# A change to a kernel

A Trainium2 kernel in raw Bass. Each change is traced through the code before it is run; then its result is given, and at the end why.

## The inputs

From the reference program:

~~~python
D_MODEL = 1024
BATCH = 1
SEQ = 256
DEPTH = 2
HEAD_DIM = 64
ROPE_THETA = 10000.0
EPS = 1e-6
Q_BLOCK = 128
A_HEADS = 4
MOBA_BLOCK = 256
MOBA_TOPK = 3
B_HEADS = 8
B_KV_HEADS = 2
WINDOW = 128
C_HEADS = 4
C_HALF = HEAD_DIM // 2
N_BRANCH = 3
D_FF = 2816
CONV_W = 3
A_W = A_HEADS * HEAD_DIM
B_QW = B_HEADS * HEAD_DIM
B_KVW = B_KV_HEADS * HEAD_DIM
C_W = C_HEADS * HEAD_DIM
IN_SIZES = (A_W, A_W, A_W, B_QW, B_KVW, B_KVW, C_W, C_W, C_W, N_BRANCH * D_MODEL)
IN_COLS = sum(IN_SIZES)
SPLIT_POINTS = tuple(np.cumsum(IN_SIZES)[:-1].tolist())
DEPTH_2 = 4
N_MIXERS = 3
RET_HEADS = 4
RET_DK = D_MODEL // RET_HEADS
RET_DV = 2 * RET_DK
RET_CHUNK = 128
GN_EPS = 1e-5
LRU_WIDTH = (5 * D_MODEL) // 4
LRU_BLOCKS = 10
LRU_BLOCK_DIM = LRU_WIDTH // LRU_BLOCKS
CONV_WIDTH = 4
LRU_C = 8.0
MLA_HEADS = 8
MLA_NOPE = 128
MLA_ROPE = 64
MLA_V = 128
MLA_Q_RANK = 384
MLA_KV_RANK = 256
ATTN_BLOCK = 128
D_FF_2 = 4 * D_MODEL
ROPE_BASE = 10000.0
LN_EPS = 1e-5
RMS_EPS = 1e-6
def setup_inputs(seed=0):
    out = dict(first_inputs(seed))
    for name, value in second_inputs(seed + 1).items():
        if name != "x":
            out[name + "_2"] = value
    return out
def setup_inputs(seed=0):
    import zlib
    import numpy as np
    out = dict(_drawn_inputs(seed))
    spreads = {}
    factors = {'qn_a': 8.0,
     'kn_a': 8.0,
     'qn_b': 8.0,
     'kn_b': 8.0,
     'sinks': 7.847,
     'qn_c': 4.759,
     'kn_c': 4.295,
     'subln': 4.365,
     'mlp_norm': 3.463,
     'conv_b': 5.791,
     'ret_gn_g_2': 8.0,
     'lru_conv_b_2': 8.0,
     'lru_b_a_2': 8.0,
     'lru_b_x_2': 8.0,
     'mla_q_norm_2': 8.0,
     'mla_kv_norm_2': 8.0,
     'mla_w_uq_2': 3.663}
    for name, (base, spread) in spreads.items():
        noise = np.random.default_rng([zlib.crc32(name.encode()), seed]).standard_normal(out[name].shape)
        drawn = base * np.exp(spread * noise) if base else spread * noise
        out[name] = __import__('jax').numpy.asarray(drawn.astype(out[name].dtype))
    for name, factor in factors.items():
        out[name] = (out[name] * factor).astype(out[name].dtype)
    return out
~~~

## The kernel

This version passes the check below. Parts that the changes do not touch are left out, as marked.

~~~python
from contextlib import ExitStack
import numpy as np
import concourse.bass as bass
from concourse import mybir
ALU = mybir.AluOpType
ACT = mybir.ActivationFunctionType
F32 = mybir.dt.float32
F32R = mybir.dt.float32r
I32 = mybir.dt.int32
AX = mybir.AxisListType.X
P = 128
S = 256
TT = S // P
D = 1024
DT = D // P
DEPTH = 2
ROWS_DMAS = 5 * DEPTH
HD = 64
EPS = 1e-6
LN_EPS = 1e-5
ALPHA = (2.0 * 4) ** 0.25
A_H, B_H, B_KV, C_H = 4, 8, 2, 4
# ... lines 23 to 39 left out
NBANK, NSUM = 8, 4
# ... lines 41 to 45 left out
C_SS64 = C_CC64 + TT * HD
C_CC32 = C_SS64 + TT * HD
# ... lines 48 to 60 left out
def shape_constants():
# ... lines 62 to 69 left out
    for dim, cc, ss in ((HD, C_CC64, C_SS64), (32, C_CC32, C_SS32)):
# ... lines 71 to 99 left out
class Ring:
# ... lines 101 to 104 left out
    def use(self, width, key=None, at=0):
        if key is not None:
            self.left[key] = [u for r, u in self.latest.items() if r >= width]
        self.width, self.at = width, at
# ... lines 109 to 119 left out
def plan():
    slots, banks, tabs, his = Ring(NSLOT), Ring(NBANK), Ring(1), Ring(1)
    banks.use(NSUM)
# ... lines 123 to 134 left out
    def head(name, weights, ns, out, keys, dmas=1):
        rows(name, 0)
        slot(weights, ns, dmas=dmas)
# ... lines 138 to 140 left out
    for L in range(DEPTH):
        head(f"n1{L}", f"w_in{L}", PAIRS[0], f"qkv{L}", [(6, tt) for tt in range(TT)])
        banks.use(NBANK)
# ... lines 144 to 151 left out
        bank(f"qk{L}", range(7))
        if L == 0:
            bank("par", [0])
        gate([3])
        bank(f"s{L}", range(4))
        gate([4, 5])
        bank(f"s{L}", range(4, 8))
        bank(f"pt{L}", range(4))
        bank(f"y{L}", [0])
        gate([6, 7])
        bank(f"s{L}", range(8, 12))
        bank(f"pt{L}", range(4, 8))
        bank(f"y{L}", [1])
        gate([8, 9])
        bank(f"s{L}", range(12, 16))
        bank(f"pt{L}", range(8, 12))
        bank(f"y{L}", [2])
        bank(f"s{L}", range(16, 20))
        gate([10])
        bank(f"pt{L}", [12, 13])
        bank(f"yt{L}", range(3), True)
        bank(f"y{L}", [3])
        gate([11])
        bank(f"pt{L}", [14, 15])
        bank(f"y{L}", [4])
        banks.use(NSUM, f"att{L}")
        slot(f"w_p{L}", [0])
        bank(f"m{L}", range(4))
        slot(f"w_p{L}", [1, 2])
        bank(f"m{L}", [4, 5])
        bank(f"yt{L}", [3], True)
        slot(f"w_p{L}", [3])
        bank(f"m{L}", [6, 8, 7, 9, 10, 11])
        for f in range(4):
            his.take(f"merged{L}", f)
        slot(f"w_out{L}", range(4))
        head(f"n2{L}", f"up{L}", [(0, i) for i in range(2)], f"uph{L}", range(TT), 2)
        bank(f"up{L}", [(0, 0)])
        his.take(f"hidb{L}", 0)
        for n in range(1, 11):
            slot(f"up{L}", [(n, 0), (n, 1)])
            bank(f"up{L}", [(n, 0)])
            if n == 1:
                bank(f"up{L}", [(0, 1)])
            bank(f"up{L}", [(n, 1)])
            if n < 9:
                slot(f"down{L}", [n])
            his.take(f"hidb{L}", n)
        slot(f"down{L}", range(9, 12))
    def mlp(n):
        head(f"ln{2 * n}", f"w1_{n}", range(2), f"w1h_{n}", range(TT))
        bank(f"w1_{n}", [0])
        his.take(f"hid{n}", 0)
        for s in range(2, 16):
            slot(f"w1_{n}", [s])
            bank(f"w1_{n}", [(s, j) for j in range(2)])
            if s == 2:
                bank(f"w1_{n}", [1])
            if s < 15:
                slot(f"w2_{n}", [s - 1])
        for s in range(1, 16):
            his.take(f"hid{n}", s)
        slot(f"w2_{n}", range(14, 17))
# ... lines 215 to 221 stand in the diff
            slot(k + "w", [c])
            bank(k + "w", [c])
        for c in (10, 12, 14):
            slot(k + "w", [c, c + 1])
            bank(k + "w", [(c, tt) for tt in range(TT)])
        tabs.take(k + "decay", 0, weight=16)
        bank(k + "s", range(4))
# ... lines 229 to 236 stand in the diff
        bank(k + "t", range(2, 8), True)
        slot(k + "wo", range(8))
    def layer_norm(n):
        tabs.take("ln", n, weight=32)
    retention(0)
    layer_norm(0)
    mlp(0)
    layer_norm(1)
    head("ln1", "lw", range(2), "lwh", range(TT))
    banks.use(NBANK)
    slot("lw", [2])
    bank("lw", [2, 0, 1])
    for c in (3, 4):
        slot("lw", [c])
        bank("lw", [c])
    tabs.take("lg", 0, weight=32)
    slot("lw", [5])
    bank("lw", [5])
    bank("lg", range(6))
    slot("lw", [6])
    bank("lw", [6])
    bank("lg", range(6, 10))
    banks.use(NSUM, "lru", 1)
    for c in range(7, 10):
        slot("lw", [c])
        bank("lw", [c])
    for g in range(3):
        his.take("lru", g)
    slot("lwo", range(5))
    layer_norm(2)
    mlp(1)
    layer_norm(3)
    rows("ln3", 0)
    slot("mw", [0, 1])
    bank("mw", [0])
    rows("ln3", 1)
    bank("mw", [1])
    banks.use(NBANK)
    slot("mw", [2], dmas=2)
    bank("mw", [2])
    bank("mc", [0, 1])
    bank("mk", [0])
    for f in range(5):
        his.take("mc", f)
    for i in range(4):
        slot("muq", [i], 3 * 2 * (NOPE + ROPE), dmas=4)
        bank("mq", ([0, 4], [1], [2, 5], [3])[i])
        if i == 0:
            bank("mc", [2])
    slot("mukv", range(2))
    bank("mkv", range(4))
    bank("ms", range(8))
    bank("mkv", [4, 6])
    bank("mp", range(4))
    bank("mkv", [5, 7])
    bank("my", range(2))
    bank("mp", range(4, 8))
    banks.use(NSUM, "mla")
    bank("mt", range(2), True)
    bank("my", range(2, 4))
    bank("mt", range(2, 4), True)
    slot("mwo", range(4))
    layer_norm(4)
# ... lines 300 to 306 left out
def build(nc, I, out):
    slots, banks, tabs, his = plan()
    with ExitStack() as ctx:
# ... lines 310 to 319 left out
        xn = sb("xn", TT, D)
# ... lines 321 to 331 left out
        bank = [ctx.enter_context(nc.psum_tensor(f"bank{r}", [P, 512], F32)) for r in range(NSUM)]
# ... lines 333 to 349 left out
        mt1 = area(0, 4, 512)
# ... lines 351 to 358 left out
        y1 = xn
# ... lines 360 to 363 left out
        cgv = area(0, 4, 2, S)
        sgl = area(2048, 4, S)
        hq = area(4096, 3, 2, S)
# ... lines 367 to 395 left out
        yT1 = parts(1, 0, 1, 2048, DT, S)
# ... lines 397 to 410 left out
        bank_full = [sem(f"bank_full{r}") for r in range(NBANK)]
        bank_read = [sem(f"bank_read{r}") for r in range(NBANK)]
        names = ("ident_loaded loaded gain_loaded pos_loaded x_loaded0 x_loaded1 rows_loaded grows_loaded tok_loaded zeroed angles_ready softplus_in softplus_exp lam_in lam_exp "
                 "x_squared var_ready std_ready xn_ready qk_squared qk_var qk_std c_scaled roped_ab roped_c "
                 "scores_max probs diff_ready yc_var yc_std yc_ready branches_added merge_added merged acc_full x_ready x_halves "
                 "conv_scaled silu_done hid_ready hid_used relu_done rot_out gn_var gn_std ro_gated "
                 "ry_ready lru_nl lru_gelu lru_exp lru_ratio lru_root lru_product lru_y mcT_ready ckv_squared ckv_var ckv_std cn_ready "
                 "mla_max mla_probs tab_full tab_free hi_out product_ready ln_mean ln_std ln_scaled trig_ready out_ready stored").split()
        V = {n: sem(n) for n in names}
# ... lines 420 to 422 left out
        class Splitter:
# ... lines 424 to 431 left out
            def through(self, u):
                self.upto(u.seq)
# ... lines 434 to 436 left out
        def _(sp):
# ... lines 438 to 463 left out
            for L in range(DEPTH):
# ... lines 465 to 496 left out
                put(slots[f"w_p{L}", 0], rows(of("w_pa"), 0))
                put(slots[f"w_p{L}", 1], rows(of("w_pb"), 0))
                put(slots[f"w_p{L}", 2], rows(of("w_pb"), 256))
                put(slots[f"w_p{L}", 3], rows(of("w_pc"), 0))
                for c in range(4):
                    put(slots[f"w_out{L}", c], rows(of("w_out"), c * 256))
# ... lines 503 to 607 left out
        def _(pe):
# ... lines 609 to 773 left out
            def down(name, s, hid0):
                pe.wait_ge(V["hid_ready"], hid0 + s)
                accumulate(slots[name, s], hidden(s), False, V["hid_used"])
# ... lines 777 to 787 left out
            pe.sem_inc(V["hid_used"], 1)
# ... lines 789 to 815 left out
            for L in range(DEPTH):
# ... lines 817 to 844 left out
                def probs(g, js, first, between=None):
# ... lines 846 to 857 left out
                    for j in range(nh):
                        in_sbuf(f"pt{L}", [js[j]])
                        for tt in range(TT):
                            if g == 0:
                                c = V1A + j * HD
                            elif g < 3:
                                c = V1B + (j % 2) * HD
                            else:
                                c = V1C + ((g - 3) * 2 + j) * HD
                            weighted(o[:, (tt * nh + j) * HD:(tt * nh + j + 1) * HD], pt1[:, g % 2, j, :],
                                     lambda k, c=c: v1[:, k, c:c + HD], tt,
# ... lines 869 to 895 left out
                def y_turned():
                    in_sbuf(f"y{L}", range(3))
                    for i in range(3):
                        transposes(banks[f"yt{L}", i], y1, 2 * i)
# ... lines 900 to 902 left out
                def merged(b, f):
                    ks = ((0, 1), (2, 3, 4, 5), (6, 7))[b]
                    o, end = open_bank(banks[f"m{L}", 4 * b + f])
                    for j in range(2):
                        for k in ks:
                            w, c = tall(slots[f"w_p{L}", k // 2].r), (2 * f + j) * P
                            product(o[:, j * S:(j + 1) * S], lambda i: w[i][:, k % 2, c:c + P],
                                    lambda i: yT1[i][:, k, :], k == ks[0], k == ks[-1],
                                    end if (j, k) == (1, ks[-1]) else None)
                in_sbuf(f"yt{L}", [0])
                arrived(slots[f"w_p{L}", 0])
                for f in range(4):
                    merged(0, f)
                freed(slots[f"w_p{L}", 0])
                in_sbuf(f"yt{L}", [1, 2])
                for c in (1, 2):
                    arrived(slots[f"w_p{L}", c])
# ... lines 920 to 922 left out
                transposes(banks[f"yt{L}", 3], y1, 6)
                merged(1, 2)
                in_sbuf(f"yt{L}", [3])
                arrived(slots[f"w_p{L}", 3])
                merged(2, 0)
                merged(1, 3)
                for c in (1, 2):
                    freed(slots[f"w_p{L}", c])
                for f in range(1, 4):
                    merged(2, f)
                freed(slots[f"w_p{L}", 3])
                sum_banks_left(f"att{L}")
                turned = rms_turned(f"n2{L}", 2 * L + 1)
                project(f"w_out{L}", 4, mrgs, lambda c: pe.wait_ge(V["merged"], L * 4 + (c + 1)), turned)
# ... lines 937 to 1144 left out
        def col(a, n=1):
            return stat[:, a:a + n]
# ... lines 1147 to 1153 left out
        Y_SSQ, Y_VAR, Y_STD, Y_R = 280, 288, 296, 304
# ... lines 1155 to 1161 left out
        def sm(g, k, tt=None, j=None):
# ... lines 1163 to 1198 left out
        def _(act):
# ... lines 1200 to 1208 left out
            for r in range(NBANK):
# ... lines 1210 to 1255 left out
            for L in range(DEPTH):
# ... lines 1257 to 1286 left out
                                last = A(o[:, tt, at:at + n], bank[u.r][:, c0:c0 + n], ACT.Copy)
                            last.then_inc(bank_read[u.r], 1)
                def gate(n):
                    u = banks[f"g{L}", n]
                    full(act, u)
                    copy(gat[:, 2 * n:2 * n + 2, :], bank[u.r][:, :].rearrange("p (a s) -> p a s", s=S), u,
                         func=ACT.Tanh, scale=0.5)
                def turned(js, g):
                    for i, j in enumerate(js):
                        u = banks[f"pt{L}", j]
                        full(act, u)
                        copy(pt1[:, g % 2, i, :], bank[u.r][:, 0:MAP], u)
                def gate_split(n):
                    weights.through(slots[f"w_in{L}", 9 + n])
                gate_split(3)
                gate(0)
                gate_split(4)
                gate(1)
                gate_split(5)
                gate(2)
                for i in range(0, 7, 2):
                    u = banks[f"qk{L}", i]
                    n = 2 if i < 6 else 1
                    full(act, u)
                    copy(qkT[:, 2 * i:2 * i + n, :], bank[u.r][:, 0:n * S].rearrange("p (a s) -> p a s", s=S), u)
                gate_split(6)
                gate(3)
                def softmax(g):
                    exps("scores_max", "probs", g, L * 5 + (g + 1), (HD if g < 3 else 32) ** -0.5, sc1,
                         g in (1, 2))
                gate_split(7)
                softmax(0)
                act.wait_ge(V["lam_in"], L + 1)
                A(col(LAM_E, 2), col(LAM, 2), ACT.Exp).then_inc(V["lam_exp"], 1)
                gate(4)
                gate_split(8)
                gate(5)
                turned((0, 1, 2, 3), 0)
                gate_split(9)
                softmax(1)
                gate(6)
                gate_split(10)
                gate(7)
                turned((4, 5, 6, 7), 1)
                gate_split(11)
                softmax(2)
                gate(8)
                weights.through(slots[f"w_p{L}", 0])
                gate(9)
                turned((8, 9, 10, 11), 2)
                softmax(3)
                weights.through(slots[f"w_p{L}", 1])
                gate(10)
                turned((12, 13), 3)
                softmax(4)
                for i in range(3):
                    hi_part(f"yt{L}", i, yT1)
                gate(11)
                turned((14, 15), 4)
                weights.through(slots[f"w_p{L}", 2])
                act.wait_ge(V["yc_var"], L + 1)
                A(col(Y_STD, 8), col(Y_VAR, 8), ACT.Sqrt).then_inc(V["yc_std"], 1)
                weights.through(slots[f"w_p{L}", 3])
                weights.through(slots[f"w_out{L}", 0])
# ... lines 1351 to 1356 stand in the diff
                for c in range(3):
                    weights.ahead(slots[f"w_out{L}", c])
                rms_norm(f"n2{L}", 2 * L + 1)
                weights.ahead(slots[f"w_out{L}", 3])
                back_copies(f"uph{L}", range(2))
                def step(s, n):
                    for gv in range(2):
                        weights.ahead(slots[f"up{L}", (s, gv)])
                        u = banks[f"up{L}", (s, gv)]
                        full(act, u)
                        for j in range(2):
                            f = gv * FFT + 2 * s + j
                            i = A(cgv[:, 2 * (s % 2) + j, gv, :], bank[u.r][:, j * S:(j + 1) * S], ACT.Identity,
                                  scale=par[:, L, PF_CW + 4 * FFT + f:PF_CW + 4 * FFT + f + 1], bias=par[:, L, PF_CB + f:PF_CB + f + 1])
                        i.then_inc(V["conv_scaled"], 1)
                        if gv:
                            evacuated(act, banks[f"up{L}", (s, 0)])
                            A(sgl[:, 2 * (s % 2):2 * (s % 2) + 2, :], cgv[:, 2 * (s % 2):2 * (s % 2) + 2, 0, :],
                              ACT.Silu).then_inc(V["silu_done"], 1)
                    if 0 < s < 9:
                        weights.ahead(slots[f"down{L}", s])
                    act.wait_ge(V["product_ready"], n + 1)
                    A(hid[0][:, s % 3, :, :], hq[:, s % 3, :, :], ACT.Copy).then_inc(V["hi_out"], 1)
                for s in range(11):
                    step(s, L * 11 + s)
                for s in (9, 10):
                    weights.ahead(slots[f"down{L}", s])
            def copies(name, k, dst, func=ACT.Copy):
                u = banks[name, k]
                full(act, u)
                copy(dst, bank[u.r][:, :].rearrange("p (a s) -> p a s", s=dst.shape[-1]), u, func=func)
            def layer_norm(n, last=False):
                roots_next()
                for tt in range(TT):
                    act.wait_ge(V["ln_mean"], 2 * n + tt + 1)
                    A(lnsq, xn[:, tt, :], ACT.Square, bias=col(LNEG + tt), accum_out=col(LSSQ + tt))
                    act.drain()
                    A(col(LSTD + tt), col(LSSQ + tt), ACT.Sqrt, scale=1.0 / D, bias=col(LEPS)).then_inc(V["ln_std"], 1)
                    if not last:
                        hi_rows(f"ln{n}", tt)
            def mlp(n):
                w1, w2 = f"w1_{n}", f"w2_{n}"
                def step(s, n):
                    weights.ahead(slots[w1, s])
                    if s < 2:
                        u = banks[w1, s]
                        full(act, u)
                        copy(hq[:, s % 3, :, :], bank[u.r][:, :].rearrange("p (a s) -> p a s", s=S), u, func=ACT.Relu)
                    if s > 1:
                        weights.ahead(slots[w2, s - 1])
                    if s > 2:
                        act.wait_ge(V["hid_used"], 1 + 16 + 13 * (n // 16) + s - 2)
                    act.wait_ge(V["product_ready"], 22 + n + 1)
                    A(hid[0][:, s % 3, :, :], hq[:, s % 3, :, :], ACT.Copy).then_inc(V["hi_out"], 1)
                back_copies(f"w1h_{n}", range(2))
                for s in range(16):
                    step(s, 16 * n + s)
                weights.ahead(slots[w2, 15])
            def project(name, n):
                for c in range(n - 1):
                    weights.ahead(slots[name, c])
            def retention(n):
                k = f"r{n}"
                def values(c):
# ... lines 1421 to 1601 left out
        def _(dve):
            T, TS, TTO = nc.vector.tensor_copy, nc.vector.tensor_scalar, nc.vector.tensor_tensor
            STT, RED = nc.vector.scalar_tensor_tensor, nc.vector.tensor_reduce
            def d():
                dve.drain()
# ... lines 1607 to 1611 left out
            def lo_part(name, k, o):
                u = banks[name, k]
                dve.wait_ge(V["hi_out"], his[name, k].uses + 1)
                k = k if isinstance(k, int) else k[1]
                TTO(o[1][:, 2 * k:2 * k + 2, :], bank[u.r][:, :].rearrange("p (a s) -> p a s", s=S),
                    f32(o[0][:, 2 * k:2 * k + 2, :]), ALU.subtract).then_inc(bank_read[u.r], 1)
# ... lines 1618 to 1635 left out
            def rstd(ssq, var, std, r, n, denom, eps, ready, rooted, count):
                TS(col(var, n), col(ssq, n), 1.0 / denom, eps, ALU.mult, ALU.add).then_inc(V[ready], 1)
# ... lines 1638 to 1640 left out
            def rms_norm(name, n):
                half = n % 2 * D
                for tt in range(TT):
# ... lines 1644 to 1647 left out
                    TS(col(N_VAR + tt), col(N_SSQ + tt), 1.0 / D, EPS, ALU.mult, ALU.add).then_inc(V["var_ready"], 1)
# ... lines 1649 to 1665 left out
            def masked_max(name, ms, sc, g, mask, scale, maxed, sink=None):
# ... lines 1667 to 1671 left out
                RED(sm(g, 0, 0), sc[:, g % 2, :, 0:P], AX, ALU.max)
                RED(sm(g, 0, 1), sc[:, g % 2, :, P:MAP], AX, ALU.max)
                d()
                if sink is None:
                    TS(sm(g, 1), sm(g, 0), -scale, None, ALU.mult).then_inc(V[maxed], 1)
                else:
                    TS(sm(g, 0), sm(g, 0), scale, None, ALU.mult)
# ... lines 1679 to 1682 left out
                    TS(sm(g, 1), sm(g, 0), -1.0, None, ALU.mult)
# ... lines 1684 to 1686 left out
            def lo_hidden(h, r):
                dve.wait_ge(V["hi_out"], h.uses + 1)
                TTO(hid[1][:, r, :, :], hq[:, r, :, :], f32(hid[0][:, r, :, :]), ALU.subtract)\
                    .then_inc(V["hid_ready"], 1)
            def angles(s):
# ... lines 1692 to 1697 left out
                if s == 1:
                    d()
                    TS(ang[:, 0:2, :], posf.rearrange("p (o s) -> p o s", o=1).to_broadcast([P, 2, S]),
                       con[:, C_INV:C_INV + 1], None, ALU.mult)
                    for i in (2, 3):
                        TS(ang[:, i, :], posf, con[:, C_INV + i - 1:C_INV + i], None, ALU.mult)
                if s == 2:
                    d()
                    TS(even, ang[:, 0:4:2, :], float(1 / (2 * np.pi)), 0.25, ALU.mult, ALU.add)
                    TS(odd, ang[:, 1:4:2, :], float(1 / (2 * np.pi)), 0.0, ALU.mult, ALU.add)
                if s in (3, 4):
                    d()
                    TS(rows, rows, turn if s == 3 else -turn, None, ALU.add)
# ... lines 1711 to 1714 left out
                if s == 8:
                    d()
                    TS(ang[:, 0:4:2, :], ang[:, 0:4:2, :], float(np.pi / 2), None, ALU.add)
                if s == 9:
                    d()
                    TS(rows, ang, 3.1415925, -3.1415925, ALU.min, ALU.max).then_inc(V["angles_ready"], 1)
            d()
            for L in range(DEPTH):
# ... lines 1723 to 1726 left out
                def heads(k, h0, nh, n, sq):
                    dve.wait_ge(V["qk_squared"], L * 3 + (k + 1))
                    for tt in range(TT):
                        RED(per_head(K_SSQ, h0, nh)[:, tt, :], sq[:, tt, :].rearrange("p (h n) -> p h n", n=n), AX,
                            ALU.add)
                    d()
                    TS(per_head(K_VAR, h0, nh), per_head(K_SSQ, h0, nh), 1.0 / n, EPS, ALU.mult, ALU.add)\
# ... lines 1734 to 1737 left out
                def gate_split(n):
                    weights.through(slots[f"w_in{L}", 9 + n])
                for i, c in enumerate(c for pair in PAIRS for c in pair):
# ... lines 1741 to 1747 left out
                    if i == 4:
                        heads(1, 0, 8, HD, tmab[0][:, :, 0:512])
                        scaled_heads(TTO, QA1, 0, 8, HD)
                    if i == 5:
                        d()
                        gained_heads(TTO, QA1, HD, ((T_QA, 4), (T_KA, 4)))
                    if i == 6:
                        d()
                        turned_heads(TTO, QA1, 8, HD, C_CC64, C_SS64, tmab)
                        d()
                        TTO(qkr[:, :, 0:512], tmab[0][:, :, 0:512], tmab[1][:, :, 0:512], ALU.add)
                    if i == 7:
                        heads(2, 8, 10, HD, sqb)
                        scaled_heads(TTO, QB1, 8, 10, HD)
                    if i == 8:
                        d()
                        gained_heads(TTO, QB1, HD, ((T_QB, 8), (T_KB, 2)))
                gate_split(3)
                d()
                turned_heads(TTO, QB1, 10, HD, C_CC64, C_SS64, tmab)
                d()
                for g in range(2):
                    o = qkr[:, :, 512:1024].rearrange("p t (j g n) -> p t j g n", g=2, n=HD)[:, :, :, g, :]
                    a, b = (tm[:, :, g * 256:(g + 1) * 256].rearrange("p t (j n) -> p t j n", n=HD)
# ... lines 1772 to 1784 left out
                def scores(g):
                    sink = (tokc[:, T_SINK:T_SINK + 8].rearrange("p (v g c) -> p g c v", v=2, g=2)[:, g - 1, :, :]
                            if g in (1, 2) else None)
                    masked_max(f"s{L}", range(4 * g, 4 * g + 4), sc1, g, band if g in (1, 2) else causal,
                               (HD if g < 3 else 32) ** -0.5, "scores_max", sink)
                def divisors(g):
# ... lines 1791 to 1796 left out
                    if g >= 3:
                        r = sm(g, 5).rearrange("p (h c) -> p h c", c=2)[:, :, 0]
                        TTO(r, sm(g, 2).rearrange("p (h c) -> p h c", c=2)[:, :, 0],
                            sm(g, 4).rearrange("p (h c) -> p h c", c=2)[:, :, 1], ALU.mult)
                        d()
                        TS(r, r, col(NLAM), None, ALU.mult)
                        d()
                        for tt in range(TT):
                            c0, c1 = tt * P, (2 * tt + 1) * P
                            for j in range(2):
                                p0, p1 = sc1[:, g % 2, 2 * j, c0:c1], sc1[:, g % 2, 2 * j + 1, c0:c1]
                                last = STT(out=p0, in0=p1, scalar=sm(g, 5, tt, 2 * j), in1=p0, op0=ALU.mult,
                                           op1=ALU.add)
                        last.then_inc(V["diff_ready"], 1)
                def values(g, js):
                    u, nh = banks[f"y{L}", g], len(js)
                    full(dve, u)
                    c = (0, 256, 512, 768, 896)[g]
                    for tt in range(TT):
                        r = sm(g, 4, tt)
                        if g >= 3:
                            r = r.rearrange("p (h c) -> p h c", c=2)[:, :, 0]
                        o = y1[:, tt, c:c + nh * HD].rearrange("p (h n) -> p h n", n=HD)
                        y = bank[u.r][:, tt * nh * HD:(tt + 1) * nh * HD].rearrange("p (h n) -> p h n", n=HD)
                        if g in (1, 2):
                            for v in range(2):
                                b = y1[:, tt, 256 + 256 * v + 128 * (g - 1):256 + 256 * v + 128 * g]
                                last = TTO(b.rearrange("p (h n) -> p h n", n=HD), y[:, v:4:2, :],
                                           spread(r, nh, HD)[:, v:4:2, :], ALU.mult)
                        else:
                            last = TTO(o, y, spread(r, nh, HD), ALU.mult)
                    last.then_inc(bank_read[u.r], 1)
                scores(0)
                T(col(SUBG + 32), con[:, C_LAM + L:C_LAM + L + 1])
                d()
                TTO(col(PROD, 64), tokc[:, T_L:T_L + 64], tokc[:, T_L + 64:T_L + 128], ALU.mult)
                TS(col(SUBG + 33), col(SUBG + 32), -1.0, 1.0, ALU.mult, ALU.add)
                d()
                RED(col(LAM, 2), col(PROD, 64).rearrange("p (a n) -> p a n", a=2), AX, ALU.add)\
                    .then_inc(V["lam_in"], 1)
                TS(tokc[:, T_SUB:T_SUB + 64], tokc[:, T_SUB:T_SUB + 64], col(SUBG + 33), None, ALU.mult)
                gate_split(7)
                divisors(0)
                scores(1)
                dve.wait_ge(V["lam_exp"], L + 1)
                TTO(col(NLAM), col(LAM_E + 1), col(LAM_E), ALU.subtract)
                d()
                TTO(col(NLAM), col(NLAM), col(SUBG + 32), ALU.subtract)
                gate_split(8)
                values(0, (0, 1, 2, 3))
                gate_split(9)
                divisors(1)
                scores(2)
                values(1, (4, 5, 6, 7))
                gate_split(11)
                divisors(2)
                scores(3)
                values(2, (8, 9, 10, 11))
                weights.through(slots[f"w_p{L}", 0])
                divisors(3)
                scores(4)
                values(3, (12, 13))
                divisors(4)
                for i in range(3):
# ... lines 1861 to 1874 stand in the diff
                    full(dve, u)
                    STT(out=(mt1 if b else mrg)[:, f, :],
                        in0=gat[:, 8 * b + 2 * f:8 * b + 2 * f + 2, :].rearrange("p a s -> p (a s)"), scalar=1.0,
# ... lines 1878 to 1884 stand in the diff
                for tt in range(TT):
                    TTO(yc[tt], yc[tt], spread(col(Y_R + 4 * tt, 4), 4, HD), ALU.mult)
                d()
                for tt in range(TT):
                    last = TTO(yc[tt], yc[tt], tokc[:, T_SUB:T_SUB + 64].rearrange("p (o n) -> p o n", o=1)
                               .to_broadcast([P, 4, HD]), ALU.mult)
                last.then_inc(V["yc_ready"], 1)
                gated(0, 2)
                gated(0, 3)
                weights.through(slots[f"w_p{L}", 3])
                def lo_merged(f):
                    dve.wait_ge(V["hi_out"], his[f"merged{L}", f].uses + 1)
# ... lines 1897 to 1920 stand in the diff
                rms_norm(f"n2{L}", 2 * L + 1)
                weights.ahead(slots[f"w_out{L}", 3])
                def step(s, n):
                    for gv in range(2):
                        weights.ahead(slots[f"up{L}", (s, gv)])
                        u = banks[f"up{L}", (s, gv)]
                        dve.wait_ge(V["conv_scaled"], n * 2 + (gv + 1))
                        for sh in (1, 2):
                            for j in range(2):
                                y = cgv[:, 2 * (s % 2) + j, gv, sh:S]
                                f = gv * FFT + 2 * s + j
                                i = STT(out=y, in0=bank[u.r][:, j * S:(j + 1) * S - sh],
                                        scalar=par[:, L, PF_CW + (2 - sh) * 2 * FFT + f:PF_CW + (2 - sh) * 2 * FFT + f + 1], in1=y,
                                        op0=ALU.mult, op1=ALU.add)
# ... lines 1935 to 1945 stand in the diff
                for s in range(11):
                    step(s, L * 11 + s)
                    if L == 0:
                        angles(s)
                for s in (9, 10):
                    weights.ahead(slots[f"down{L}", s])
            def copies(name, k, dst):
                u = banks[name, k]
                full(dve, u)
                T(dst, bank[u.r][:, :].rearrange("p (a s) -> p a s", s=dst.shape[-1])).then_inc(bank_read[u.r], 1)
            def layer_norm(n, last=False):
                dve.wait_ge(V["tab_full"], tabs["ln", n].fills)
                for tt in range(TT):
                    dve.wait_ge(V["acc_full"], 8 + 2 * n + tt + 1)
                    STT(out=xn[:, tt, :], in0=x[:, tt, :], scalar=ALPHA, in1=acc[:, tt, :], op0=ALU.mult, op1=ALU.add,
                        accum_out=col(LSUM + tt))
                    d()
                    TS(col(LNEG + tt), col(LSUM + tt), -1.0 / D, None, ALU.mult).then_inc(V["ln_mean"], 1)
                    d()
                    STT(out=x[:, tt, :], in0=xn[:, tt, :], scalar=col(LNEG + tt), in1=tab[:, 0:D], op0=ALU.add, op1=ALU.mult)
                    dve.wait_ge(V["ln_std"], 2 * n + tt + 1)
                    nc.vector.reciprocal(col(LR + tt), col(LSTD + tt))
                    d()
                    for h in range(HALVES):
                        c = slice(h * 512, (h + 1) * 512)
                        STT(out=x[:, tt, c], in0=x[:, tt, c], scalar=col(LR + tt), in1=tab[:, D + h * 512:D + (h + 1) * 512],
                            op0=ALU.mult, op1=ALU.add).then_inc(V["out_ready" if last else "ln_scaled"], 1)
                    if not last:
                        lo_rows(f"ln{n}", tt)
                dve.drain().then_inc(V["tab_free"], 1)
            def mlp(n):
                w1, w2 = f"w1_{n}", f"w2_{n}"
                def step(s):
                    if s != 2:
                        weights.ahead(slots[w1, s])
                    h = hq[:, s % 3, :, :]
                    if s < 2:
                        evacuated(dve, banks[w1, s])
                        TTO(h, h, h, ALU.mult).then_inc(V["product_ready"], 1)
                    else:
                        for j in range(2):
                            u = banks[w1, (s, j)]
                            full(dve, u)
                            RED(h[:, j, :], bank[u.r][:, :].rearrange("p (i s) -> p s i", i=2), AX, ALU.add)\
                                .then_inc(bank_read[u.r], 1)
                        d()
                        STT(out=h, in0=h, scalar=0.0, in1=h, op0=ALU.max, op1=ALU.mult).then_inc(V["product_ready"], 1)
                        if s == 2:
                            weights.ahead(slots[w1, s])
                    if s > 1:
                        weights.ahead(slots[w2, s - 1])
                    lo_hidden(his[f"hid{n}", s], s % 3)
                for s in range(16):
                    step(s)
                weights.ahead(slots[w2, 15])
            def project(name, n):
                for c in range(n - 1):
                    weights.ahead(slots[name, c])
            def softplus():
                TS(col(SPZ, LT), parg[:, G_LAM:G_LAM + LT], -1.0, None, ALU.mult)
                d()
                TTO(col(SPA, LT), parg[:, G_LAM:G_LAM + LT], col(SPZ, LT), ALU.max).then_inc(V["softplus_in"], 1)
                dve.wait_ge(V["softplus_exp"], 1)
                TS(col(SPZ2, LT), col(SPE, LT), 2.0, None, ALU.add)
# ... lines 2010 to 2016 left out
                TS(col(SPQ, LT), col(SPZ2, LT), 1 / 17, 1 / 15, ALU.mult, ALU.add)
                for n in (13, 11, 9, 7, 5, 3, 1):
# ... lines 2019 to 2021 left out
                    TS(col(SPQ, LT), col(SPQ, LT), 1 / n, None, ALU.add)
                d()
                TTO(col(SPQ, LT), col(SPQ, LT), col(SPZ, LT), ALU.mult)
                TS(col(SPE, LT), parg[:, G_LAM:G_LAM + LT], -1.0, 0.0, ALU.mult, ALU.max)
                d()
                TS(col(SPQ, LT), col(SPQ, LT), 8.0, None, ALU.mult)
                TS(col(SPE, LT), col(SPE, LT), 4.0, None, ALU.mult)
                TS(parg[:, G_BA:G_BA + 2 * LT], parg[:, G_BA:G_BA + 2 * LT], 0.5, None, ALU.mult)
# ... lines 2030 to 2053 left out
            def retention(n):
# ... lines 2055 to 2093 left out
                for h in range(RH):
# ... lines 2095 to 2103 left out
                    TS(col(LVAR, 2), col(MV, 4).rearrange("p (t c) -> p t c", c=2)[:, :, 1], LN_EPS, None, ALU.add)\
# ... lines 2105 to 2108 left out
                    for tt, u in enumerate(us):
                        TS(ro[:, tt, h * RDV:(h + 1) * RDV], bank[u.r][:, :], col(MV + 2 * tt), col(LR + tt),
# ... lines 2111 to 2212 left out
            def normed(i, c0, n):
                dve.wait_ge(V["ckv_squared"], i + 1)
                TS(col(C_VAR + 2 * i, 2), col(C_SSQ + 2 * i, 2), 1.0 / n, EPS, ALU.mult, ALU.add).then_inc(V["ckv_var"], 1)
# ... lines 2216 to 2218 left out
                for tt in range(TT):
                    last = TS(mcn[:, tt, c0:c0 + n], mc[:, tt, c0:c0 + n], col(C_R + 2 * i + tt), None, ALU.mult)
# ... lines 2221 to 2250 left out
                full(dve, u)
                T(mv[:, 1, g * 512:(g + 1) * 512], bank[u.r][:, :]).then_inc(bank_read[u.r], 1)
            def mla_out(g):
                for tt in range(TT):
                    u = banks["my", 2 * g + tt]
                    full(dve, u)
                    TTO(y2[:, tt, g * 512:(g + 1) * 512].rearrange("p (h n) -> p h n", n=P),
                        bank[u.r][:, :].rearrange("p (h n) -> p h n", n=P), spread(sm(g, 4, tt), 4, P), ALU.mult)\
                        .then_inc(bank_read[u.r], 1)
            def mla_divisors(g):
                dve.wait_ge(V["mla_probs"], g + 1)
                nc.vector.reciprocal(sm(g, 4), sm(g, 2))
                d()
            mla_max(0)
            mla_max(1)
            values_out(0)
            mla_divisors(0)
            for j in range(4):
                u = banks["mp", j]
                full(dve, u)
                T(pt2[:, 0, j, :], bank[u.r][:, 0:MAP]).then_inc(bank_read[u.r], 1)
            values_out(1)
            mla_out(0)
            weights.ahead(slots["muq", 3])
            mla_divisors(1)
            for i in range(2):
                lo_part("mt", i, yT2)
            mla_out(1)
            weights.ahead(slots["mukv", 0])
            weights.ahead(slots["mukv", 1])
            weights.ahead(slots["mwo", 0])
            for i in range(2, 4):
                lo_part("mt", i, yT2)
            for c in range(1, 3):
                weights.ahead(slots["mwo", c])
            layer_norm(4)
            weights.ahead(slots["mwo", 3])
            mlp(2)
            layer_norm(5)
            weights.ahead(slots["w2_2", 16])
            retention(1)
            layer_norm(6)
            weights.ahead(slots["r1wo", 7])
            mlp(3)
            layer_norm(7, True)
        @block.gpsimd
        def _(pool):
            TTO, T, TS = nc.gpsimd.tensor_tensor, nc.gpsimd.tensor_copy, nc.gpsimd.tensor_scalar
            for L in range(DEPTH):
                pool.wait_ge(V["c_scaled"], L + 1)
                pool.wait_ge(V["tok_loaded"], (L + 1) * (16 * 12))
                scaled_heads(TTO, QC1, 18, 16, 32)
                pool.drain()
                gained_heads(TTO, QC1, 32, ((T_QC, 8), (T_KC, 8)))
                pool.drain()
                turned_heads(TTO, QC1, 16, 32, C_CC32, C_SS32, tmc)
                pool.drain()
                TTO(qkr[:, :, 1152:1664], tmc[0], tmc[1], ALU.add).then_inc(V["roped_c"], 1)
                for f in range(4):
                    evacuated(pool, banks[f"m{L}", 4 + f])
                    TTO(mrg[:, f, :], mrg[:, f, :], mt1[:, f, :], ALU.add).then_inc(V["branches_added"], 1)
                def gated(s, n, used):
                    pool.wait_ge(V["hid_used"], used)
                    evacuated(pool, banks[f"up{L}", (s, 1)])
# ... lines 2315 to 2321 stand in the diff
                c, s = tm[:, 2 * (n % 2), :], tm[:, 2 * (n % 2) + 1, :]
                TTO(out1, c[:, 0:S], s[:, S:2 * S], ALU.subtract)
                TTO(out2, c[:, S:2 * S], s[:, 0:S], ALU.add).then_inc(V["rot_out"], 1)
            def retention(n):
                for c in range(8):
                    o = rq if c < 4 else rk
                    rotate(banks[f"r{n}w", c], (0, 11)[n] + c, rtm, o[:, 2 * (c % 4), :], o[:, 2 * (c % 4) + 1, :])
            retention(0)
            retention(1)
_INS = """x attn_norm w_in qn_a kn_a qn_b kn_b sinks qn_c kn_c lam_q1 lam_k1 lam_q2 lam_k2 subln w_pa w_pb w_pc
w_out mlp_norm w_up conv_w conv_b w_down positions_2 ret_w_in_2 ret_gn_g_2 ret_w_o_2 lru_w_in_2 lru_conv_w_2
lru_conv_b_2 lru_w_a_2 lru_b_a_2 lru_w_x_2 lru_b_x_2 lru_lam_2 lru_w_o_2 mla_w_in_2 mla_q_norm_2 mla_kv_norm_2
mla_w_uq_2 mla_w_ukv_2 mla_w_o_2 ln_g_2 ln_b_2 mlp_w1_2 mlp_w2_2""".split()
def kernel(**inputs):
    import concourse.bacc as bacc
    from concourse.bass_utils import run_bass_kernel_spmd
    nc = bacc.Bacc("TRN2", target_bir_lowering=False, num_devices=1, dynamic_dma_scratch_size=1024)
    arrays = {f"in_{n}": np.ascontiguousarray(inputs[n]) for n in _INS}
    arrays["in_consts"], arrays["in_decay"] = shape_constants()
    aps = {n[3:]: nc.dram_tensor(n, a.shape, mybir.dt.from_np(a.dtype), kind="ExternalInput").ap()
           for n, a in arrays.items()}
    out = nc.dram_tensor("out", (1, S, D), F32, kind="ExternalOutput").ap()
    build(nc, aps, out)
    r = run_bass_kernel_spmd(nc, [arrays], core_ids=[0])
    return r.results[0]["out"]
~~~

## The check

Each version is built for the chip and then run in the instruction-level simulator with its race detector on. The run must end, and the outputs must be finite and agree with the reference within bounds. A version can fail by a data race, a semaphore race, a deadlock, NaN or inf, wrong values, a read of memory that it has not written, or a refusal by the build. The simulator fills memory that was never written with NaN and refuses most reads of bytes that still belong to an earlier tile. The race detector takes semaphore waits and drains, with what follows from them, as order. Queue order serves between TensorE's matmuls and transposes, except in the row-tile case below; on another engine it does not order a compute instruction's write after an earlier compute instruction's read, whatever the distance. It also counts as data races, when nothing orders them, two engines on one PSUM bank and 32-partition quadrant, reads included; two matmuls from different row tiles of one tiling mode into one bank and quadrant; and two Pool instructions in which different Q7 cores both read or both write the same 16 partitions, the cores being counted from each operand's start partition. A wait on an engine's compute instruction covers its earlier compute instructions. Most reads of SBUF or PSUM bytes last written under another tensor's name are refused, padding included.

## Change 1, to the kernel above

~~~diff
--- before.py
+++ after.py
@@ -215,7 +215,7 @@
     def retention(n):
         k = f"r{n}"
         head("ln5" if n else "x0", k + "w", (8, 9), k + "w", [(8, tt) for tt in range(TT)])
-        banks.use(NBANK)
+        banks.use(NBANK, None, 0 if n else NBANK - 1)
         if n == 0:
             bank("par", [1])
         for c in range(8):
@@ -229,8 +229,7 @@
         for h in range(4):
             bank(k + "o", [2 * h, 2 * h + 1])
             if h == 3:
-                last = banks[k + "o", 7].r
-                banks.use(NSUM, k, last + 1 if last < NSUM else 0)
+                banks.use(NSUM, k)
                 bank(k + "t", range(2), True)
             slot(k + "w", [16 + 2 * h, 17 + 2 * h])
             bank(k + "w", [(16 + 2 * h, tt) for tt in range(TT)])
@@ -1351,6 +1350,8 @@
                 hi_part(f"yt{L}", 3, yT1)
                 weights.through(slots[f"w_out{L}", 1])
                 for f in range(4):
+                    if f > 1:
+                        weights.through(slots[f"w_out{L}", f])
                     act.wait_ge(V["merge_added"], L * 4 + (1 + f))
                     A(mrgs[0][:, 2 * f:2 * f + 2, :], mrg[:, f, :].rearrange("p (a s) -> p a s", s=S), ACT.Copy, scale=0.5)\
                         .then_inc(V["hi_out"], 1)
@@ -1861,14 +1862,7 @@
                     lo_part(f"yt{L}", i, yT1)
                 weights.through(slots[f"w_p{L}", 1])
                 values(4, (14, 15))
-                d()
-                yc = [y1[:, tt, 768:1024].rearrange("p (h n) -> p h n", n=HD) for tt in range(TT)]
-                for tt in range(TT):
-                    TTO(mt1[:, 3, tt * C_H * HD:(tt + 1) * C_H * HD], y1[:, tt, 768:1024], y1[:, tt, 768:1024], ALU.mult)
-                d()
-                RED(col(Y_SSQ, 8), mt1[:, 3, :].rearrange("p (h n) -> p h n", n=HD), AX, ALU.add)
-                d()
-                TS(col(Y_VAR, 8), col(Y_SSQ, 8), 1.0 / HD, EPS, ALU.mult, ALU.add).then_inc(V["yc_var"], 1)
+                weights.through(slots[f"w_p{L}", 2])
                 evacuated(dve, banks[f"g{L}", 11])
                 def gated(b, f):
                     u = banks[f"m{L}", 4 * b + f]
@@ -1878,7 +1872,13 @@
                         in1=bank[u.r][:, :], op0=ALU.add, op1=ALU.mult).then_inc(bank_read[u.r], 1)
                 gated(0, 0)
                 gated(0, 1)
-                weights.through(slots[f"w_p{L}", 2])
+                yc = [y1[:, tt, 768:1024].rearrange("p (h n) -> p h n", n=HD) for tt in range(TT)]
+                for tt in range(TT):
+                    TTO(mt1[:, 3, tt * C_H * HD:(tt + 1) * C_H * HD], y1[:, tt, 768:1024], y1[:, tt, 768:1024], ALU.mult)
+                d()
+                RED(col(Y_SSQ, 8), mt1[:, 3, :].rearrange("p (h n) -> p h n", n=HD), AX, ALU.add)
+                d()
+                TS(col(Y_VAR, 8), col(Y_SSQ, 8), 1.0 / HD, EPS, ALU.mult, ALU.add).then_inc(V["yc_var"], 1)
                 dve.wait_ge(V["yc_std"], L + 1)
                 nc.vector.reciprocal(col(Y_R, 8), col(Y_STD, 8))
                 d()
@@ -1897,24 +1897,32 @@
                     STT(out=mrgs[1][:, 2 * f:2 * f + 2, :], in0=mrg[:, f, :].rearrange("p (a s) -> p a s", s=S),
                         scalar=0.5, in1=f32(mrgs[0][:, 2 * f:2 * f + 2, :]), op0=ALU.mult, op1=ALU.subtract)\
                         .then_inc(V["merged"], 1)
-                def added(f):
+                def gated_last(f):
                     dve.wait_ge(V["branches_added"], L * 4 + (1 + f))
                     gated(2, f)
+                def added(f):
+                    gated_last(f)
                     d()
+                    summed(f)
+                def summed(f):
                     TTO(mrg[:, f, :], mrg[:, f, :], mt1[:, f, :], ALU.add).then_inc(V["merge_added"], 1)
                 gated(1, 0)
                 gated(1, 1)
+                lo_part(f"yt{L}", 3, yT1)
                 weights.through(slots[f"w_out{L}", 0])
-                lo_part(f"yt{L}", 3, yT1)
                 gated(1, 2)
                 added(0)
                 gated(1, 3)
                 lo_merged(0)
                 weights.through(slots[f"w_out{L}", 1])
-                for f in range(1, 4):
-                    added(f)
-                    if f > 1:
-                        lo_merged(f - 1)
+                added(1)
+                gated_last(2)
+                lo_merged(1)
+                summed(2)
+                weights.through(slots[f"w_out{L}", 2])
+                lo_merged(2)
+                added(3)
+                weights.through(slots[f"w_out{L}", 3])
                 lo_merged(3)
                 for c in range(3):
                     weights.ahead(slots[f"w_out{L}", c])
@@ -1935,11 +1943,11 @@
                             if sh == 1:
                                 d()
                         i.then_inc(bank_read[u.r], 1)
-                    if s == 0:
-                        dve.wait_ge(V["hid_used"], 1 + 8 * L)
+                    if s == 10:
+                        dve.wait_ge(V["hid_used"], 9 + 8 * L)
                         dve.wait_ge(V["silu_done"], n + 1)
                         d()
-                        TTO(hq[:, 0, :, :], sgl[:, 0:2, :], cgv[:, 0:2, 1, :], ALU.mult).then_inc(V["product_ready"], 1)
+                        TTO(hq[:, 1, :, :], sgl[:, 0:2, :], cgv[:, 0:2, 1, :], ALU.mult).then_inc(V["product_ready"], 1)
                     if 0 < s < 9:
                         weights.ahead(slots[f"down{L}", s])
                     lo_hidden(his[f"hidb{L}", s], s % 3)
@@ -2315,7 +2323,7 @@
                     pool.wait_ge(V["silu_done"], n + 1)
                     TTO(hq[:, s % 3, :, :], sgl[:, 2 * (s % 2):2 * (s % 2) + 2, :],
                         cgv[:, 2 * (s % 2):2 * (s % 2) + 2, 1, :], ALU.mult).then_inc(V["product_ready"], 1)
-                for s in range(1, 11):
+                for s in range(10):
                     gated(s, L * 11 + s, 1 + 8 * L + max(s - 2, 0))
             def rotate(u, n, tm, out1, out2):
                 evacuated(pool, u)
~~~

### Trace

1. The hunks in order.
 - Plan, `banks.use(NBANK, None, 0 if n else NBANK - 1)`: start bank of retention's 8-bank ring. It touches bank 7 for `par` 1.
 - Plan, `banks.use(NSUM, k)`: start at bank 0 for `r0t`/`r1t`.
 - ACT: `weights.through(w_out, f)` for f = 2, 3 before the merged hi copies.
 - DVE: the yc square/RED/TS block moves after `gated(0, 0)` and `gated(0, 1)`, and the `d()` after `values(4, ...)` goes. It touches `y1`, `mt1[:, 3]`, `Y_SSQ`, `Y_VAR` and `yc_var`.
 - DVE: the merge tail is reordered around `lo_part(yt, 3)`, `gated_last(2)`, `lo_merged(1)`, `summed(2)` and `through(w_out, 2/3)`.
 - DVE takes the s = 10 product and Pool takes s = 0..9. They touch `hq`, `product_ready` and `hid_used`.

2. Banks in retention 0. `par` takes bank 7, so c = 0..7 take 0..7. The pairs for 10, 12, 14 take 0..5, and the four `s` take 6, 7, 0, 1. Then o0, o1 take 2, 3 and w16 takes 4, 5; o2, o3 take 6, 7 and w18 takes 0, 1; o4, o5 take 2, 3 and w20 takes 4, 5; o6, o7 take 6, 7. Retention 1 has no `par` and starts c = 0 at bank 0, so it gives the same numbers. The old expression for last = 7 yields 0, as now. For n = 0 it yielded 1, because last was 0. Both retentions now have the layout that n = 1 already had, with t0, t1 at 0, 1 and w22 at 2, 3. The banks left at `r >= 4` are w20 on 4, 5 and o6, o7 on 6, 7, and `left[key]` still collects them.

3. Could `par` on bank 7 meet the sums of the previous layer? Banks 4 to 7 are outside the NSUM ring and serve the sums. The plan takes `par` after the head keys (8, 0) and (8, 1), whose matmuls contract over all of x for both token tiles. That x comes from reading every sum bank. The TensorE lines for `par` are left out, so their place is known only from the plan order. Bank 7 is next used by c = 7, which the ring makes wait for the `par` read. No cycle shows.

4. ACT's added waits. At f = 2, ACT calls `through(w_out, 2)`, then waits `merge_added` 4L+3. DVE reaches `summed(2)` after `lo_merged(1)`, which needs the hi copy for f = 1 that ACT has already passed. DVE's `through(w_out, 2)` follows `summed(2)`, and ACT has reached its own by then. At f = 3 ACT may need DVE's lo of `w_out` 2, which DVE makes before `lo_merged(2)`. Can the loads be blocked? The m order is 0-3, 4, 5, yt3, 6, 8, 7, 9, 10, 11 on banks 0-3, 0, 1, 2, 3, 0, 1, 2, 3, 0. m11 needs only m8 read, by `gated(2, 0)` in `added(0)`. TensorE can therefore free all four `w_p` slots before f = 2. The Splitter body is left out; nothing printed closes a cycle.

5. `lo_part(yt, 3)` now stands before `through(w_out, 0)`. It needs ACT's `hi_part`, which follows ACT's `through(w_out, 0)`. Its transposes go into bank 2 and need `gated(0, 2)` read and `yc_ready`, both earlier on DVE. `gated(1, 2)` is not needed. DVE's earlier split to `w_p` 3 is already done, so the order moves forward.

6. The moved yc block, deadlock first. `gated(0, 0)` waits for m0, which needs yt0 in SBUF and `w_p` 0; DVE did both before. ACT's Sqrt waits `yc_var` after `through(w_p, 2)`, and DVE now does `through(w_p, 2)` before `gated(0, 0)`. No wait points backwards.

7. The removed `d()`: does the TTO over `y1[:, tt, 768:1024]` read what `values(4)` wrote at 896:1024 with nothing between? Between them stand `through(w_p, 2)`, `evacuated` of g11 and the STTs of `gated(0, 0)` and `gated(0, 1)`. No printed semaphore provably carries the completion of `values(4)`: whether m0 or m1 reuses the bank of y4 depends on left-out plan lines. This is a same-engine read after write, not adjacent. The Trainium skill (VectorE, on the DRAIN) reports stale reads between two consecutive DVE ops, and says that one intervening DVE op removes it. Two whole STTs intervene. The check's unconditional refusal of queue order names a write after an earlier read, which this is not.

8. Does the same block contain a write after a read? `mt1[:, 3]` is written by the TTO. The last DVE users of score storage, the STTs in `divisors(4)`, signal `diff_ready`; TensorE consumes that, and `full(dve, y4)` in `values(4)` follows it. `lo_part`, `values` and `gated(0, f)` do not read `mt1`. Later, `gated(1, 3)` overwrites `mt1[:, 3]` after RED, with drains between. The in-place `yc` products follow the drains after the squares. These accesses are ordered.

9. `gated_last(2)`, `lo_merged(1)`, `summed(2)`: the STT writes `mt1[:, 2]`, and the TTO reads it without the former `d()`. The `hi_out` wait in `lo_merged(1)` goes back only to the sum for f = 1, so it does not cover the STT. One DVE STT, from `mrg[:, 1]` into `mrgs[1]`, lies between. By the same skill statement the value has landed. `summed(2)` writes `mrg[:, 2]`, which no earlier DVE instruction read; Pool's read is covered by `branches_added`. `gated(2, 2)` overwrites `mt1[:, 2]` after Pool's read, also under `branches_added`. Only the non-adjacent read after write remains here.

10. Product at s = 10 on DVE: slot 10 % 3 = 1 matches `hq[:, 1]`, and 10 % 2 = 0 matches `sgl[:, 0:2]` and `cgv[:, 0:2]`. Pool's old threshold was 1 + 8L + 8 = 9 + 8L, the value now waited. The previous readers of `hq[:, 1]` are s = 7: ACT's copy is covered by `silu_done` n+1, and DVE's `lo_hidden(7)` by the `d()` in the branch. The same drain covers the `cgv` STTs. Nothing between the wait and the product feeds down 1..8.

11. Product at s = 0 on Pool: `max(0 - 2, 0)` = 0 gives `hid_used` 1 + 8L, as DVE had. `evacuated` of up (0, 1) covers earlier DVE accesses and `silu_done` covers ACT's. Middle trip s = 3 overwrites `hq[:, 0]`: the up (3, 1) release follows `lo_hidden(0)`, and silu 3 follows ACT's copy 0. Last Pool trip s = 9 uses slot 0 and halves 2:4, as before. ACT's `cgv` rewrite at s = 2 follows its own `product_ready` wait for s = 0. Pool's operands span all partitions in SBUF, so they are legal.

12. Can `product_ready` be met by a foreign increment? DVE's increment for s = 10 comes after `lo_hidden(9)`, which waits for ACT's copy 9, itself after Pool's increment 10. Pool's first increment in L = 1 follows DVE's release of the new up (0, 1), and thus DVE's s = 10. The counts stay 11 per layer, and `22 + n + 1` in the mlp still fits.

13. Weighing: banks, counters and slots agree. The riskiest new access is `summed(2)` reading `mt1[:, 2]` without a drain. It is closed by the intervening STT in `lo_merged(1)`, and the `y1` read is closed in the same way. If the detector demands a drain even there, a data race would come first. The forecast is a pass, with that reservation.

Verdict before the run: it passes the check (chance of passing: 66 in 100).

### Result

The version failed with a data race.

~~~text
RaceCondition: Single-core race (core 0)
READ(xn) without proper synchronization with prior op WRITE(xn) which is DVE instruction #161, but this READ is only synchronized with DVE instructions through #159.
Prior Instruction I-16548 : DVE TensorTensor wait:S[bank_full6]>=9 out=[dt.float32@xn_set+896:[[2048, 128], [1, 128]]] in=[dt.float32@acc_set+1024:[[2048, 128], [1, 128]], dt.float32@stat_set+804:[[1024, 128], [2, 2], [0, 64]]] op=AluOpType.mult 
Current Instruction I-16557 : DVE TensorTensor out=[dt.float32@arena_set+1536:[[17408, 128], [1, 256]]] in=[dt.float32@xn_set+768:[[2048, 128], [1, 256]], dt.float32@xn_set+768:[[2048, 128], [1, 256]]] op=AluOpType.mult 
~~~

## Trying a fix

Both instructions are on DVE. The prior one, I-16548 (#161), is the tt = 0 product of `values(4, (14, 15))`: it writes `xn` at 896, 128 wide. The current one, I-16557, is the tt = 0 square, which reads `xn` at 768, 256 wide, so it includes those columns; it is ordered only through #159. Step 7 found this uncovered read and dismissed it because two STTs intervene. The detector takes waits and drains, not distance. Nor does bank reuse help: the prior instruction waits `bank_full6`, while step 4 puts m0 and m1 on banks 0 and 1. The removed `d()` set it off. A drain directly before the squares supplies the order and covers both token tiles. Step 9 has the same slip: `summed(2)` reads `mt1[:, 2]` from `gated_last(2)` with only `lo_merged(1)` between. It needs a drain too.

~~~diff
--- before.py
+++ after.py
@@ -1873,4 +1873,5 @@
                 gated(0, 0)
                 gated(0, 1)
+                d()
                 yc = [y1[:, tt, 768:1024].rearrange("p (h n) -> p h n", n=HD) for tt in range(TT)]
                 for tt in range(TT):
@@ -1919,4 +1920,5 @@
                 gated_last(2)
                 lo_merged(1)
+                d()
                 summed(2)
                 weights.through(slots[f"w_out{L}", 2])
~~~

The first drain completes both products of `values(4)` before either square reads `y1`; the second completes `gated_last(2)` before `summed(2)` reads `mt1[:, 2]`. The moved block and the new merge order remain. Drains change no count, bank or address and wait on no other engine, so they close no cycle. The remaining risk lies in code after the failing point: the exchanged products at s = 0 and s = 10, the retention banks and left-out lines. A pass is likely. Chance of passing: 85 in 100.

The patched version passed the check.

The pass confirms that the two drains together satisfy the check. The first cures the reported race. The second was not tested alone. By the check's rule it is needed, since the printed code has no drain, and no wait that reaches back to the write, between `gated_last(2)` and `summed(2)`. The moved squares, the new merge order, the exchanged products and the bank layout stay. The patch gives up running the squares and `summed(2)` undrained behind the STTs before them. The printed code shows no further place to mend. The patched version was not run on a chip.

## Why change 1 failed

The deciding rule comes from the check's text: waits and drains, with what follows from them, count as order, and between compute instructions of one engine queue order serves only for TensorE's matmuls and transposes, except in the row-tile case. A DVE read after a DVE write therefore needs one of the two, even with instructions between.

Before the change, the `d()` directly after `values(4, (14, 15))` gave the squares that order, and the `d()` in `added(f)` gave it to each sum that reads `mt1[:, f]`.

On a chip harm is unlikely: the Trainium skill's VectorE page measured stale reads between consecutive ops, removed by one intervening DVE op, and here the two `gated` STTs intervene. There page and checker disagree. This chip case is not run.

The trace in hindsight. Step 7 found the exact pair and closed it wrongly: "Two whole STTs intervene." It used a chip measurement to answer a question about the checker. It then took the check's sentence on "a write after an earlier read" as if it exempted a read after a write.

Step 9 made the same argument for `mt1[:, 2]`. It correctly showed that the `hi_out` wait in `lo_merged(1)` reaches back only to the sum for f = 1, then accepted one STT as order. The patched version drains before `summed(2)`, so it lacks this gap; no run showed a race there. Step 13 repeated that an intervening STT closes both reads, which is false for this check. It named the risk as a reservation but forecast a pass.

To carry over. When a change removes or moves a drain between a VectorE write and a VectorE read of the same bytes, look for a drain, or a wait that reaches back to that write. Intervening VectorE instructions may suffice on the chip by the skill page's measurement, but this checker does not count them as order. On every engine but TensorE the check's text also refuses queue order for a write after an earlier read, whatever the distance.
